# A change to a kernel

A Trainium2 kernel in raw Bass. Each change is traced through the code before it is run; then its result is given, and at the end why.

## The inputs

From the reference program:

~~~python
D_MODEL = 1024
BATCH = 1
SEQ = 1024
DEPTH = 1
DEC_BATCH = 8
DEC_SEQ = 4
PAST_LEN = 4096
PAGE_SIZE = 128
HEAD_DIM = 64
N_GROUPS = 3
HEADS_PER_GROUP = 4
N_HEADS = N_GROUPS * HEADS_PER_GROUP
D_ATT = N_HEADS * HEAD_DIM
D_ATT_OUT = HEADS_PER_GROUP * HEAD_DIM
WINDOWS = (128, 512, 2048)
DILATIONS = (1, 4, 16)
C_CONV = D_MODEL
CONV_WIDTH = 31
D_FF = -(-8 * D_MODEL // (3 * 256)) * 256
N_IN = 3 * D_ATT + 2 * C_CONV + 2 * D_MODEL
RMS_EPS = 1e-6
LN_EPS = 1e-5
NEG_INF = -1e30
ATT_SCALE = HEAD_DIM ** -0.5
kernel_name = "dilated_window_conformer_conv_gated_hybrid_step"
_drawn_inputs = setup_inputs
def setup_inputs(seed: int = 0) -> dict:
    key = jax.random.key(seed)
    ks = jax.random.split(key, 24)
    f32 = jnp.float32
    nrm = lambda k, shape, scale: jax.random.normal(k, shape, f32) * scale
    lens = [min(w, PAST_LEN) for w in WINDOWS]
    return {
        "x_prompt": nrm(ks[0], (BATCH, SEQ, D_MODEL), 1.0),
        "x_sample": nrm(ks[1], (DEC_BATCH, DEC_SEQ, D_MODEL), 1.0),
        "cache_kv_w128": nrm(ks[2], (DEPTH, DEC_BATCH, lens[0], 2, HEADS_PER_GROUP, HEAD_DIM), 1.0),
        "cache_kv_w512": nrm(ks[3], (DEPTH, DEC_BATCH, lens[1], 2, HEADS_PER_GROUP, HEAD_DIM), 1.0),
        "cache_kv_w2048": nrm(ks[4], (DEPTH, DEC_BATCH, lens[2], 2, HEADS_PER_GROUP, HEAD_DIM), 1.0),
        "state_conv": nrm(ks[5], (DEPTH, DEC_BATCH, CONV_WIDTH - 1, C_CONV), 0.5),
        "norm_mix_w": 1.0 + nrm(ks[6], (DEPTH, D_MODEL), 0.02),
        "w_in": nrm(ks[7], (DEPTH, D_MODEL, N_IN), D_MODEL ** -0.5),
        "q_norm_w": 1.0 + nrm(ks[8], (DEPTH, HEAD_DIM), 0.02),
        "k_norm_w": 1.0 + nrm(ks[9], (DEPTH, HEAD_DIM), 0.02),
        "w_att": nrm(ks[10], (DEPTH, D_ATT_OUT, D_MODEL), D_ATT_OUT ** -0.5),
        "conv_w": nrm(ks[11], (DEPTH, CONV_WIDTH, C_CONV), CONV_WIDTH ** -0.5),
        "conv_b": nrm(ks[12], (DEPTH, C_CONV), 0.02),
        "conv_ln_w": 1.0 + nrm(ks[13], (DEPTH, C_CONV), 0.02),
        "conv_ln_b": nrm(ks[14], (DEPTH, C_CONV), 0.02),
        "w_conv_out": nrm(ks[15], (DEPTH, C_CONV, D_MODEL), C_CONV ** -0.5),
        "w_out": nrm(ks[16], (DEPTH, D_MODEL, D_MODEL), D_MODEL ** -0.5),
        "norm_ffn_w": 1.0 + nrm(ks[17], (DEPTH, D_MODEL), 0.02),
        "w_gate_up": nrm(ks[18], (DEPTH, D_MODEL, 2 * D_FF), D_MODEL ** -0.5),
        "w_down": nrm(ks[19], (DEPTH, D_FF, D_MODEL), D_FF ** -0.5),
    }
def setup_inputs(seed=0):
    import zlib
    import numpy as np
    out = dict(_drawn_inputs(seed))
    spreads = {}
    factors = {'q_norm_w': 8.0,
     'k_norm_w': 3.685,
     'conv_b': 4.033,
     'conv_ln_w': 6.61,
     'conv_ln_b': 8.0,
     'norm_ffn_w': 4.034}
    for name, (base, spread) in spreads.items():
        noise = np.random.default_rng([zlib.crc32(name.encode()), seed]).standard_normal(out[name].shape)
        drawn = base * np.exp(spread * noise) if base else spread * noise
        out[name] = __import__('jax').numpy.asarray(drawn.astype(out[name].dtype))
    for name, factor in factors.items():
        out[name] = (out[name] * factor).astype(out[name].dtype)
    return out
~~~

## The kernel

This version passes the check below. Parts that the changes do not touch are left out, as marked.

~~~python
from contextlib import ExitStack
import concourse.bass as bass
from concourse import mybir
F32 = mybir.dt.float32
F32R = mybir.dt.float32r
ALU = mybir.AluOpType
ACT = mybir.ActivationFunctionType
AX_X = mybir.AxisListType.X
ds = bass.ds
P = 128
D = 1024
SEQ = 1024
DEC_B, DEC_S = 8, 4
NS = DEC_B * DEC_S
T = SEQ + NS
NCH = 3
CH = T // NCH
PC2 = SEQ - 2 * CH
KT = D // P
HD = 64
NG, NH = 3, 4
GW = NH * HD
DATT = NG * GW
WIN = (128, 512, 2048)
DIL = (1, 4, 16)
CW = 31
HIST = CW - 1
SEG = HIST + DEC_S
ULEN = HIST + SEQ + DEC_B * SEG
DFF = 2816
FT = DFF // P
SCALE = HD ** -0.5
RMS_EPS, LN_EPS = 1e-6, 1e-5
NEG = -1e30
OFF_Q = 0
OFF_UA = 3 * DATT
OFF_UB = OFF_UA + D
OFF_GA = OFF_UB + D
OFF_GB = OFF_GA + D
# ... lines 40 to 46 left out
NIT = FT // 2
NJOBS = FFN0 + 6 * NIT
# ... lines 49 to 52 left out
FREED_BY_ACT = KT
TAPS_GLU = 13
TAPS_QKV = 9
V_B, V_LW, V_LB, V_NF = CW, CW + 1, CW + 2, CW + 3
NVEC = CW + 4
SW = 256 + 8
def build(nc, a):
# ... lines 60 to 62 left out
    def at(name, shape, dt, offset):
        return nc.alloc_sbuf_tensor_at(name, shape, dt, offset=offset)
    def perm(name, shape, dt=F32):
        n = 4
        for s in shape[1:]:
            n *= s
        t = at(name, shape, dt, cursor[0])
        cursor[0] += (n + 31) // 32 * 32
        return t
    ident = perm("ident", [P, P])
# ... lines 73 to 76 left out
    smask = perm("smask", [P, NG, 2 * P])
    vec = perm("vec", [P, KT, NVEC])
    qkw = perm("qkw", [P, 2])
# ... lines 80 to 86 left out
    REG = KT * T * 4
    S1, S2, S3, S4, S5 = (R0 + i * REG for i in range(5))
    xhi = at("xhi", [P, KT, T], F32R, S1)
    xlo = at("xlo", [P, KT, T], F32R, S2)
    conv = at("conv", [P, KT, T], F32, S3)
    misc = S4
    zt = [at(f"zt{i}", [P, T], F32, misc + i * T * 4) for i in range(2)]
    sg = at("sg", [P, T], F32, misc + 2 * T * 4)
    sqb = at("sqb", [P, T], F32, misc + 3 * T * 4)
    rsb = at("rsb", [P, T], F32, misc + 4 * T * 4)
    U0 = misc + 5 * T * 4
    u = at("u", [P, KT, ULEN], F32, U0)
    utail = at("utail", [P, KT, NS], F32, misc + 2 * T * 4)
    urow = at("urow", [HIST, D], F32, U0 + KT * ULEN * 4 + 4096)
    urows = at("urows", [NS, D], F32, U0 + KT * ULEN * 4 + 8192)
    sprod = at("sprod", [P, DEC_B, DEC_S, CW], F32, U0 + KT * ULEN * 4)
    xtok = at("xtok", [P, KT + 1, D], F32, S3)
    wb = at("wb", [P, D], F32, S3 + 9 * D * 4)
    vrow = at("vrow", [P, D], F32, S3 + 10 * D * 4)
    srow = at("srow", [P, 2, D], F32, S3 + 11 * D * 4)
    assert S3 + 13 * D * 4 <= U0
    junk = at("junk", [P, D], F32, U0 + KT * ULEN * 4)
    qk = at("qk", [P, NG, 4, T], F32, S1)
    vt = [at(f"vt{i}", [P, 2, T], F32, S1 + (12 + 2 * i) * T * 4) for i in range(2)]
    othi = at("othi", [P, 2, T], F32R, S1 + 12 * T * 4)
    otlo = at("otlo", [P, 2, T], F32R, S1 + 14 * T * 4)
    o12 = at("o12", [P, 2, KT, SW], F32, S1)
    cur2 = [S4]
    def reg(name, shape, dt=F32):
        n = 4
        for x in shape[1:]:
            n *= x
        t = at(name, shape, dt, cur2[0])
        cur2[0] += (n + 31) // 32 * 32
        return t
# ... lines 122 to 159 left out
    aclo = [at(f"aclo{i}", [P, 2, T], F32R, S4 + (4 + 2 * i) * T * 4) for i in range(2)]
    sil = [at(f"sil{i}", [P, T], F32, S5 + i * T * 4) for i in range(2)]
    ytok = [at(f"ytok{i}", [P, D], F32, S5 + i * D * 4) for i in range(4)]
    ps = ctx.enter_context(nc.psum_tensor("ps", [P, 8, 512], F32))
    def sem(name):
        return ctx.enter_context(nc.semaphore(name))
    s_const = sem("s_const")
    s_ut, s_urow = sem("s_ut"), sem("s_urow")
    s_x = [sem(f"s_x{t}") for t in range(KT + 1)]
    s_ss, s_rs, s_xs, s_tr, s_ahi, s_alo = (sem(n) for n in ("s_ss", "s_rs", "s_xs", "s_tr", "s_ahi", "s_alo"))
    s_vt, s_vec, s_stt, s_stu, s_pad = (sem(n) for n in ("s_vt", "s_vec", "s_stt", "s_stu", "s_pad"))
    s_raw = [sem(f"s_raw{i}") for i in range(2)]
    s_hi, s_lo, s_pe = sem("s_hi"), sem("s_lo"), sem("s_pe")
    s_z = [sem(f"s_z{i}") for i in range(2)]
    s_zfd = [sem(f"s_zfd{i}") for i in range(2)]
    s_zfa = [sem(f"s_zfa{i}") for i in range(2)]
    s_sig, s_conv = sem("s_sig"), sem("s_conv")
# ... lines 177 to 190 left out
        sem(n) for n in ("s_prod", "s_sc", "s_row", "s_rowT", "s_rowt", "s_snew", "s_prow", "s_pexp", "s_ppT", "s_ptr", "s_pv", "s_kcf"))
# ... lines 192 to 197 left out
        sem(n) for n in ("s_xT", "s_xte", "s_x1c", "s_sqj", "s_sqs", "s_r2", "s_r2s", "s_n", "s_nhi", "s_nlo"))
# ... lines 199 to 202 left out
    def job_use(n):
        if n < ATT0:
            return n
        if n < CO0:
            return Z_ATT0 + 4 * (n - ATT0) + 3
        if n < FFN0 + 4:
            return Z_CO0 + n - CO0
        if n >= NJOBS - 2:
            return Z_FFN0 + 12 * NIT - (8 if n == NJOBS - 2 else 4) + 3
        k, i = (n - FFN0 - 4) % 6, (n - FFN0 - 4) // 6
        return Z_FFN0 + 4 + 12 * i + (0, 1, 2, 3, 7, 11)[k]
    def finished(eng, n):
        use = job_use(n)
        eng.wait_ge(s_z[use % 2], NCH * (use // 2 + 1))
    ATT_BLOCKS = [(g, b) for g in range(NG) for b in range(KT)]
    NB = len(ATT_BLOCKS)
    def two_key_blocks(g, b):
        return (g == 0 and b > 0) or (g == 1 and b % 2 == 1)
    KV_MOVES = []
# ... lines 222 to 224 left out
    MOVES = [(g, mv) for g in range(NG) for mv in KV_MOVES[g] + [("s", 0), ("s", 1)]]
    w_in = a["w_in"][0]
    scr_z = a["scr_z"]
    def win_cols(c0):
        return w_in[:, ds(c0, P)].rearrange("(k p) f -> p k f", p=P)
    scr_q, scr_o = a["scr_q"], a["scr_o"]
    NOUT_C = 1 + DEC_B + 1 + 4 + 16 + NG * DEC_B
    NCACHE = 2 * DEC_B + 4 * DEC_B + 1
    def tile_cols(w, c0):
        return w[0][:, ds(c0, P)].rearrange("(k p) f -> p k f", p=P)
    def att_half(h):
        return a["w_att"][0][:, h * 512:(h + 1) * 512].rearrange("(k p) f -> p k f", p=P)
    def down_half(i, h):
        return a["w_down"][0][ds(i * (2 * P), 2 * P), h * 512:(h + 1) * 512].rearrange("(k p) f -> p k f", p=P)
    def z(s, c):
        return ps[:, 3 * s + c, 0:CH]
    def cols(c):
        return slice(c * CH, (c + 1) * CH)
    def permuted(g, dst, src, c):
        d = DIL[g]
        n = CH if c < 2 else PC2
        if d == 1:
            return [(dst[:, cols(c)], src)]
        to = dst[:, 0:SEQ].rearrange("p (r i) -> p i r", r=d)[:, c * CH // d:(c * CH + n) // d, :]
        pairs = [(to, src[:, 0:n].rearrange("p (i r) -> p i r", r=d))]
        if c == 2:
            pairs.append((dst[:, SEQ:T], src[:, PC2:CH]))
        return pairs
    block = ctx.enter_context(nc.Block())
    @block.sync
    def _(sp):
        def load(slot, src, wait_lo=None):
            if wait_lo is not None:
                sp.wait_ge(s_lo, wait_lo)
            k = src.shape[1]
            sp.dma_start(raw[slot][:, :].rearrange("p (k f) -> p k f", k=k), src).then_inc(s_raw[slot], 16)
        for t in range(KT):
            sp.dma_start(xtok[:, t, :], a["x_prompt"][0, t * P:(t + 1) * P, :]).then_inc(s_x[t], 16)
            if t == 0:
                sp.dma_start(wb[:, :], a["norm_mix_w"].partition_broadcast(P).rearrange("q a d -> q (a d)")).then_inc(s_const, 16)
                sp.dma_start(ident[:, :], a["c_ident"]).then_inc(s_const, 16)
        sp.dma_start(xtok[0:NS, KT, :], a["x_sample"].rearrange("b s d -> (b s) d")).then_inc(s_x[KT], 16)
        sp.dma_start(vrow[0:CW, :], a["conv_w"][0]).then_inc(s_const, 16)
        for i, n in enumerate(("conv_b", "conv_ln_w", "conv_ln_b", "norm_ffn_w")):
            sp.dma_start(vrow[CW + i:CW + i + 1, :], a[n]).then_inc(s_const, 16)
        for h in range(2):
            sp.dma_start(srow[0:4 * HIST, h, :], a["state_conv"][0, 4 * h:4 * h + 4].rearrange("b r c -> (b r) c")).then_inc(s_const, 16)
        for t_, n_ in ((headmean, "c_headmean"), (allmean, "c_allmean"), (band, "c_band"), (pair, "c_pair")):
            sp.dma_start(t_[:, :], a[n_]).then_inc(s_const, 16)
        sp.dma_start(smask[:, :, :], a["c_smask"]).then_inc(s_const, 16)
        load(0, win_cols(OFF_UA))
        load(1, win_cols(OFF_UB))
        with nc.allow_non_contiguous_dma(reason="128 weights"):
            for i, n in enumerate(("q_norm_w", "k_norm_w")):
                for h in range(2):
                    sp.dma_start(qkw[HD * h:HD * h + HD, i:i + 1], a[n].rearrange("a d -> d a")).then_inc(s_const, 16)
        with sp.Fori(1, KT) as j:
            load(0, win_cols(j * P + OFF_UA), 2 * j - 1)
            load(1, win_cols(j * P + OFF_UB), 2 * j)
        def store(m):
            n = m - QKV0
            if n < 6 * NG:
                sp.wait_ge(s_ztd, NCH * (n + 1))
            else:
                sp.wait_ge(s_zta, NCH * (n - 6 * NG + 1))
            sp.dma_start(scr_z[n], zt[m % 2][:, :]).then_inc(s_zst[m % 2], 16)
# ... lines 291 to 306 left out
        for i in range(2):
            sp.wait_ge(s_zst[i], 16 * (ATT0 - QKV0) // 2)
            sp.wait_ge(s_z[i], NCH * (ATT0 // 2))
        def load_v(g):
            if g == 2:
                sp.wait_ge(s_vfree, 1)
            sp.dma_start(vt[g % 2][:, :, :], scr_z[6 * g + 4:6 * g + 6].rearrange("n p t -> p n t")).then_inc(s_vin[g % 2], 16)
# ... lines 314 to 316 left out
        sp.wait_ge(s_urow, 1)
        sp.dma_start(a["conv_prompt"][0, 0], urow[0:HIST, :]).then_inc(s_out, 16)
        sp.wait_ge(s_urow, 2)
        for b in range(DEC_B):
            sp.dma_start(a["conv_sample"][0, b, HIST - DEC_S:HIST, :], urows[DEC_S * b:DEC_S * b + DEC_S, :]).then_inc(s_out, 16)
        for g in range(NG):
            n = len(KV_MOVES[g]) + 2
# ... lines 324 to 333 left out
            else:
                for r in range(16):
                    sp.dma_start(out[r:SEQ:16, :], rows[HD * (r % 2):HD * (r % 2) + HD, r // 2, :]).then_inc(s_out, 16)
            for b in range(DEC_B):
                sp.dma_start(a[f"kv_sample{g}"][0, b, WIN[g] - DEC_S:WIN[g]].rearrange("t k h d -> t (k h d)"),
# ... lines 339 to 363 left out
        def cache_tile(n, kind, g, b):
            c = a[("cache_kv_w128", "cache_kv_w512", "cache_kv_w2048")[g]][0, b, :, kind].rearrange("t h d -> t (h d)")
            if n >= 4:
                if n - 4 < NG * DEC_B:
                    sp.wait_ge(s_prod, n - 4 + 1)
                else:
                    sp.wait_ge(s_kcf, n - 4 - NG * DEC_B + 1)
            if g == 0:
                sp.dma_start(kc[n % 4][:, 0, :], c).then_inc(s_kc[n % 4], 16)
            else:
                sp.dma_start(kc[n % 4][:, :, :], c.rearrange("(i r) d -> i r d", r=DIL[g])[:, 0:DEC_S, :]).then_inc(s_kc[n % 4], 16)
# ... lines 375 to 383 left out
        def gate_load(n):
            if n >= 2:
                if n - 2 < KT:
                    sp.wait_ge(s_zfd[(n - 2) % 2], NCH * (GATE0 // 2 + (n - 2) // 2 + 1))
                else:
                    sp.wait_ge(s_zfd[(n - 2) % 2], NCH * (GATE0 // 2 + (n - 2) // 2 + 1))
            else:
                sp.wait_ge(s_oTl, 6)
            src = 6 * NG + (2 * n if n < KT else 2 * (n - KT) + 1)
            sp.dma_start(sgs[n % 2][:, :], scr_z[src]).then_inc(s_sgs[n % 2], 16)
        def xj_load(j):
            if j >= 2:
                sp.wait_ge(s_xT, 3 * (j - 1))
            sp.dma_start(xj[j % 2][:, 0:KT, :], a["x_prompt"][0, :, j * P:(j + 1) * P].rearrange("(t p) f -> p t f", p=P)).then_inc(s_xj[j % 2], 16)
            sp.dma_start(xj[j % 2][0:NS, KT, :], a["x_sample"].rearrange("b s d -> (b s) d")[:, j * P:(j + 1) * P]).then_inc(s_xj[j % 2], 16)
# ... lines 399 to 426 left out
        for t in range(KT + 1):
# ... lines 428 to 430 left out
            dst = a["y_prompt"][0, t * P:(t + 1) * P, :] if t < KT else a["y_sample"].rearrange("b s d -> (b s) d")
            sp.dma_start(dst, ytok[t % 4][0:n, :]).then_inc(s_yst[t % 4], 16)
        for i in range(4):
            sp.wait_ge(s_yst[i], 16 * ((KT + 1 + 3 - i) // 4))
# ... lines 435 to 437 left out
    def _(pool):
        for g, name in enumerate(("cache_kv_w128", "cache_kv_w512", "cache_kv_w2048")):
            keep = WIN[g] - DEC_S
            for b in range(DEC_B):
                src = a[name][0, b, DEC_S:WIN[g]].rearrange("t k h d -> t (k h d)")
                dst = a[f"kv_sample{g}"][0, b, 0:keep].rearrange("t k h d -> t (k h d)")
                if g == 2:
                    for q in range(4):
                        pool.wait_ge(s_lo, FFN0 + 1 + (4 * b + q) * 2)
                        r = slice(q * keep // 4, (q + 1) * keep // 4)
                        pool.dma_start(dst[r, :], src[r, :]).then_inc(s_cache, 16)
                else:
                    pool.wait_ge(s_lo, (4 if g else 2) * b + 3)
                    pool.dma_start(dst, src).then_inc(s_cache, 16)
        pool.dma_start(a["conv_sample"][0, :, 0:HIST - DEC_S, :], a["state_conv"][0, :, DEC_S:HIST, :]).then_inc(s_cache, 16)
    NC0 = 2 + 5 + 2 + 1 + 4 + 4
    @block.tensor
    def _(pe):
        def split_products(out, w, k, rhs_hi, rhs_lo, first, last):
            wh, wl = w
            pe_mm = nc.tensor.matmul
            pe_mm(out, wh, rhs_hi, start=first, stop=False)
            pe_mm(out, wh, rhs_lo, start=False, stop=False)
            return pe_mm(out, wl, rhs_hi, start=False, stop=last)
        def wk(slot, k):
            return (whi[slot][:, k * P:(k + 1) * P], wlo[slot][:, k * P:(k + 1) * P])
        pe.wait_ge(s_const, 16 * NC0)
        for t in range(KT + 1):
            n = P if t < KT else NS
            pe.wait_ge(s_xs, t + 1)
            for h in range(2):
                grp = 2 * t + h
                if grp >= 4:
                    pe.wait_ge(s_alo, grp - 3)
                for k in range(4):
                    mm = nc.tensor.transpose(ps[:, grp % 4, k * n:(k + 1) * n],
                                             xtok[0:n, t, (4 * h + k) * P:(4 * h + k + 1) * P], ident[0:n, 0:n])
                mm.then_inc(s_tr, 1)
        for k in range(KT):
            mm = nc.tensor.transpose(ps[:, 4, k * NVEC:(k + 1) * NVEC], vrow[0:NVEC, k * P:(k + 1) * P], ident[0:NVEC, 0:NVEC])
        mm.then_inc(s_vt, 1)
        hn = 4 * HIST
        for k in range(KT):
            if k >= 2:
                pe.wait_ge(s_stu, k - 1)
            for h in range(2):
                mm = nc.tensor.transpose(ps[:, 5 + k % 2, h * hn:(h + 1) * hn], srow[0:hn, h, k * P:(k + 1) * P], ident[0:hn, 0:hn])
            mm.then_inc(s_stt, 1)
        def tile_job(slot, n, rhs_hi, rhs_lo, free=None, after=None):
            pe.wait_ge(s_lo, n + 1)
            for c in range(NCH):
                if free:
                    pe.wait_ge(free[0][slot], free[1] + c)
                for k in range(KT):
                    mm = split_products(z(slot, c), wk(slot, k), k, rhs_hi[:, k, cols(c)], rhs_lo[:, k, cols(c)], k == 0, k == KT - 1)
                mm.then_inc(s_z[slot], 1)
                if after:
                    after(c)
        pe.wait_ge(s_alo, 2 * (KT + 1))
        pe.wait_ge(s_stu, KT)
        for s in range(2):
            tile_job(s, s, xhi, xlo)
        with pe.Fori(1, KT) as j:
            for s in range(2):
                tile_job(s, 2 * j + s, xhi, xlo, (s_zfd, NCH * j - (NCH - 1)))
        with pe.Fori(0, NG) as g:
            for i in range(6):
                def mean_squares(c, i=i):
                    q = NCH * (i - 1) + c
                    pe.wait_ge(s_sq, 12 * g + (q + 1))
                    if q >= 2:
                        pe.wait_ge(s_sqrt, 12 * g + (q - 1))
                    nc.tensor.matmul(ps[:, 6 + q % 2, 0:CH], headmean[:, :], sqb[:, cols(c)], start=True, stop=True).then_inc(s_ssr, 1)
                tile_job(i % 2, 6 * g + (QKV0 + i), xhi, xlo, (s_zfd, 3 * NCH * g + (NCH * (QKV0 // 2 + i // 2 - 1) + 1)),
                         after=mean_squares if 1 <= i <= 4 else None)
# ... lines 513 to 540 left out
        for n, (g, mv) in enumerate(MOVES):
# ... lines 542 to 561 left out
            if mv == ("s", 1):
                nc.tensor.drain().then_inc(s_vfree, 1)
        def scores(n):
            g, b = ATT_BLOCKS[n]
            if n >= 2:
                pe.wait_ge(s_max, n - 1)
            w = 2 * P if two_key_blocks(g, b) else P
            k0 = (b + 1) * P - w
            for h in range(NH):
                r = slice(HD * (h % 2), HD * (h % 2) + HD)
                mm = nc.tensor.matmul(ps[:, 2 * (n % 2) + h % 2, (h // 2) * 256:(h // 2) * 256 + w], qk[r, g, h // 2, b * P:(b + 1) * P],
                                      qk[r, g, 2 + h // 2, k0:k0 + w], start=True, stop=True)
            mm.then_inc(s_S, 1)
        def turn_probs(n):
            g, b = ATT_BLOCKS[n]
            pe.wait_ge(s_P, n + 1)
            if n >= 1:
                pe.wait_ge(s_pta, n)
                pe.wait_ge(s_ptd, n)
            two = two_key_blocks(g, b)
            for x in range(2 if two else 1):
                for h in range(NH):
                    to = ps[:, 4 + x, h * P:(h + 1) * P] if two else ps[:, 4 + h // 2, (h % 2) * P:(h % 2 + 1) * P]
                    mm = nc.tensor.transpose(to, pb[:, n % 2, h, x * P:(x + 1) * P], ident[:, :])
            mm.then_inc(s_PT, 1)
        def weighted_sums(n):
            g, b = ATT_BLOCKS[n]
            pe.wait_ge(s_pta, n + 1)
            pe.wait_ge(s_ptd, n + 1)
            if n >= 2:
                pe.wait_ge(s_Oe, n - 1)
            nk = 2 if two_key_blocks(g, b) else 1
            for h in range(NH):
                for x in range(nk):
                    mm = nc.tensor.matmul(ps[:, 6 + n % 2, h * HD:(h + 1) * HD], pt[:, n % 2, x * NH + h, :],
                                          kv[:, g, b + 1 - nk + x, 1, h * HD:(h + 1) * HD], start=x == 0, stop=x == nk - 1)
            mm.then_inc(s_O, 1)
# ... lines 599 to 664 left out
        def turn_x(j, c):
            r = 3 * j + c
            if r >= 2:
                pe.wait_ge(s_xte, r - 1)
            if c == 0:
                pe.wait_ge(s_xj[j % 2], 32 * (j // 2 + 1))
            for x in range(4 if c < 2 else 1):
                n = P if c < 2 else NS
                mm = nc.tensor.transpose(ps[:, 6 + r % 2, x * P:x * P + n], xj[j % 2][0:n, 4 * c + x, :], ident[0:n, 0:n])
            mm.then_inc(s_xT, 1)
# ... lines 675 to 681 left out
        for c in range(NCH):
            if c == 2:
                pe.wait_ge(s_r2s, 1)
            nc.tensor.matmul(ps[:, 6 + c % 2, 0:CH], allmean[:, :], sqs[:, cols(c)], start=True, stop=True).then_inc(s_r2, 1)
        def down(i, n, zn, b, half):
            pe.wait_ge(s_lo, n + 1)
            for j in range(4):
                s = j % 2
                for c in range(NCH):
                    pe.wait_ge(s_zfd[s], NCH * zn + (NCH * (j // 2 - FREED_BY_ACT - 1) + c + 1))
                    for k in range(2):
                        w0 = k * 512 + j * P
                        mm = split_products(z(s, c), (whi[half][:, w0:w0 + P], wlo[half][:, w0:w0 + P]), k,
                                            achi[b][:, k, cols(c)], aclo[b][:, k, cols(c)], k == 0, k == 1)
                    mm.then_inc(s_z[s], 1)
        pe.wait_ge(s_nlo, KT)
        for t in range(4):
# ... lines 699 to 720 left out
    def _(act):
        def split_hi(slot, n, z2, first=False):
            act.wait_ge(s_raw[slot], 16 * z2 + 16)
            if isinstance(n, int) and n >= 2:
                finished(act, n - 2)
            elif not first:
                act.wait_ge(s_z[slot], NCH * z2)
            nc.scalar.copy(whi[slot][:, :], raw[slot][:, :]).then_inc(s_hi, 1)
        act.wait_ge(s_pad, 1)
        def stats(t):
            n = P if t < KT else NS
            act.wait_ge(s_x[t], 16)
            act.activation(junk[0:n, :], xtok[0:n, t, :], ACT.Square, accum_out=ss[0:n, t:t + 1])
            act.drain()
            act.activation(rs9[0:n, t:t + 1], ss[0:n, t:t + 1], ACT.Sqrt, bias=eps[0:n, 0:1], scale=1.0 / D).then_inc(s_rs, 1)
        def evac(t):
            n = P if t < KT else NS
            for h in range(2):
                act.wait_ge(s_tr, 2 * t + h + 1)
                act.copy(xhi[:, 4 * h:4 * h + 4, t * P:t * P + n],
                         ps[:, (2 * t + h) % 4, 0:4 * n].rearrange("p (k n) -> p k n", k=4)).then_inc(s_ahi, 1)
        for t in range(KT + 2):
            if t <= KT:
                stats(t)
            if t == 1:
                split_hi(0, 0, 0, first=True)
                split_hi(1, 1, 0, first=True)
            if t >= 1:
                evac(t - 1)
        def glu_sigmoid(j, first=False):
            split_hi(0, 2 * j + 2, j + 1)
            for c in range(NCH):
                act.wait_ge(s_z[1], NCH * j + (c + 1))
                if not first:
                    act.wait_ge(s_zfd[0], NCH * j + (c + 1 - NCH))
                act.activation(sg[:, cols(c)], z(1, c), ACT.Sigmoid).then_inc(s_sig, 1)
            split_hi(1, 2 * j + 3, j + 1)
        glu_sigmoid(0, first=True)
        with act.Fori(1, KT) as j:
            glu_sigmoid(j)
        for g in range(NG):
            for i in range(6):
                m = QKV0 + 6 * g + i
                s = m % 2
                for c in range(NCH):
                    if 1 <= i <= 4:
                        q = 12 * g + NCH * (i - 1) + c
                        act.wait_ge(s_ssr, q + 1)
                        if i > 1:
                            act.wait_ge(s_ztd, NCH * (m - 2 - QKV0) + c + 1)
                        act.activation(rsb[:, cols(c)], ps[:, 6 + q % 2, 0:CH], ACT.Sqrt, bias=eps[:, 0:1]).then_inc(s_sqrt, 1)
                    act.wait_ge(s_z[s], NCH * (m // 2) + c + 1)
                    if i < 4:
                        act.activation(sqb[:, cols(c)], z(s, c), ACT.Square).then_inc(s_sq, 1)
                split_hi(s, m + 2, m // 2 + 1)
        for j in range(KT):
            for s in range(2):
                m = GATE0 + 2 * j + s
                split_hi(s, m + 2, m // 2 + 1)
                for c in range(NCH):
                    act.wait_ge(s_z[s], NCH * (m // 2) + c + 1)
                    act.wait_ge(s_zst[s], 16 * ((m - QKV0) // 2))
                    act.activation(zt[s][:, cols(c)], z(s, c), ACT.Sigmoid).then_inc(s_zta, 1)
                    act.drain().then_inc(s_zfa[s], 1)
        act.wait_ge(s_ut, 1)
        act.copy(urow[:, :].rearrange("p (a b) -> p a b", a=2), ps[0:HIST, 0:2, :]).then_inc(s_urow, 1)
        act.wait_ge(s_ut, 2)
        act.copy(urows[:, :].rearrange("p (a b) -> p a b", a=2), ps[0:NS, 2:4, :]).then_inc(s_urow, 1)
# ... lines 789 to 796 left out
        for c in range(NCH):
            act.activation(lrs[:, cols(c)], ps[:, 4 + c, 0:CH], ACT.Sqrt, bias=eps[:, 1:2]).then_inc(s_ln["root"], 1)
        for k in range(KT):
            act.wait_ge(s_ln["norm"], k + 1)
            act.activation(conv[:, k, :], conv[:, k, :], ACT.Silu, bias=vec[:, k, V_LB:V_LB + 1], scale=vec[:, k, V_LW:V_LW + 1]).then_inc(s_ln["act"], 1)
        def move_out(eng, n, sem_):
            g, mv = MOVES[n]
# ... lines 804 to 819 left out
        def exps(n):
            g, b = ATT_BLOCKS[n]
            act.wait_ge(s_max, n + 1)
            w = 2 * P if two_key_blocks(g, b) else P
            row = o0[:, b, :] if g == 0 else ob[:, n % 4, :]
            for h in range(NH):
                last = act.activation(pb[:, n % 2, h, 0:w], pb[:, n % 2, h, 0:w], ACT.Exp, bias=nmx[:, n % 2, h:h + 1], scale=SCALE,
                                      accum_out=row[:, GW + NH + h:GW + NH + h + 1])
            last.then_inc(s_P, 1)
        def probs_out(n):
            g, b = ATT_BLOCKS[n]
            act.wait_ge(s_PT, n + 1)
            if n >= 2:
                act.wait_ge(s_O, n - 1)
            if two_key_blocks(g, b):
                act.copy(pt[:, n % 2, NH:2 * NH, :], ps[:, 5, :].rearrange("p (h q) -> p h q", h=NH)).then_inc(s_pta, 1)
            else:
                act.copy(pt[:, n % 2, 2:NH, :], ps[:, 5, 0:2 * P].rearrange("p (h q) -> p h q", h=2)).then_inc(s_pta, 1)
        def outputs(n):
            g, b = ATT_BLOCKS[n]
            act.wait_ge(s_O, n + 1)
            row = o0[:, b, :] if g == 0 else ob[:, n % 4, :]
            act.copy(row[:, 0:GW], ps[:, 6 + n % 2, 0:GW]).then_inc(s_Oe, 1)
# ... lines 843 to 872 left out
        for j in range(KT):
            for c in range(NCH):
                act.wait_ge(s_ht, NCH * j + c + 1)
                act.copy(hhi[:, j, cols(c)], ht[j % 2][:, cols(c)]).then_inc(s_hhi, 1)
            split_hi(j % 2, CO0 + j + 2, (CO0 + j + 2) // 2)
        def x_out(j, c):
            r = 3 * j + c
            act.wait_ge(s_xT, r + 1)
            if j >= 1:
                act.wait_ge(s_x1, NCH * j)
            n = 512 if c < 2 else NS
            act.copy(xtj[:, c * 512:c * 512 + n], ps[:, 6 + r % 2, 0:n]).then_inc(s_xte, 1)
# ... lines 885 to 892 left out
        for c in range(NCH):
            act.wait_ge(s_r2, c + 1)
            act.activation(sqs[:, cols(c)], ps[:, 6 + c % 2, 0:CH], ACT.Sqrt, bias=eps[:, 0:1]).then_inc(s_r2s, 1)
        for k in range(KT):
            act.wait_ge(s_n, k + 1)
            act.copy(nhi[:, k, :], ht[k % 2][:, :]).then_inc(s_nhi, 1)
        def ffn_up(e, n0, cc, after_first=True):
            for t in range(2):
                for c in range(NCH):
                    act.wait_ge(s_z[0], cc["z0"] + (NCH * t + c + 1))
                    if after_first:
                        act.wait_ge(s_alo2, cc["q"] + (NCH * (t - 2) + c + 1))
                    act.activation(sil[t][:, cols(c)], z(0, c), ACT.Silu).then_inc(s_sil, 1)
                split_at(0, n0 + 2 * t + 2, cc["r"] + (t + 1), cc["z0"] + NCH * (t + 1), 0)
                for c in range(NCH):
                    act.wait_ge(s_gt, cc["q"] + (NCH * t + c + 1))
                    act.copy(achi[e][:, t, cols(c)], sil[t][:, cols(c)]).then_inc(s_ahi2, 1)
                split_at(1, n0 + 2 * t + 3, cc["r"] + (t + 1), cc["z0"] + NCH * (t + 1), 1)
        def split_at(slot, n, r, zc, zs):
            act.wait_ge(s_raw[slot], 16 * r + 16)
            act.wait_ge(s_z[zs], zc)
            nc.scalar.copy(whi[slot][:, :], raw[slot][:, :]).then_inc(s_hi, 1)
        ffn_up(0, FFN0, {"z0": NCH * (Z_FFN0 // 2), "q": 0, "r": FFN0 // 2}, after_first=False)
        with act.Fori(0, (NIT - 1) // 2) as ii:
# ... lines 917 to 930 left out
    def _(dve):
        V = nc.vector
        def split_lo(slot, n, z2):
            dve.wait_ge(s_hi, n + 1)
            V.tensor_tensor(wlo[slot][:, :], raw[slot][:, :], whi[slot][:, :].bitcast(F32), ALU.subtract).then_inc(s_lo, 1)
        V.memset(eps[:, 0:1], RMS_EPS)
        V.memset(eps[:, 1:2], LN_EPS)
        V.memset(u[:, :, 0:HIST], 0.0).then_inc(s_pad, 1)
        dve.wait_ge(s_const, 16 * NC0)
        def scale(t):
            n = P if t < KT else NS
            dve.wait_ge(s_rs, t + 1)
            V.reciprocal(rs9[0:n, t:t + 1], rs9[0:n, t:t + 1])
            dve.drain()
            V.scalar_tensor_tensor(xtok[0:n, t, :], xtok[0:n, t, :], rs9[0:n, t:t + 1], wb[0:n, :], ALU.mult, ALU.mult).then_inc(s_xs, 1)
        def evac(t):
            n = P if t < KT else NS
            for h in range(2):
                dve.wait_ge(s_ahi, 2 * t + h + 1)
                dst = slice(t * P, t * P + n)
                V.tensor_tensor(xlo[:, 4 * h:4 * h + 4, dst], ps[:, (2 * t + h) % 4, 0:4 * n].rearrange("p (k n) -> p k n", k=4),
                                xhi[:, 4 * h:4 * h + 4, dst].bitcast(F32), ALU.subtract).then_inc(s_alo, 1)
        for t in range(KT + 2):
            if t <= KT:
                scale(t)
            if t == 2:
                split_lo(0, 0, 0)
                split_lo(1, 1, 0)
            if t >= 1:
                evac(t - 1)
        dve.wait_ge(s_vt, 1)
        V.tensor_copy(vec[:, :, :], ps[:, 4, 0:KT * NVEC].rearrange("p (k v) -> p k v", k=KT)).then_inc(s_vec, 1)
        for k in range(KT):
            dve.wait_ge(s_stt, k + 1)
            V.tensor_copy(u[:, k, HIST + SEQ:].rearrange("p (b r) -> p b r", b=DEC_B)[:, :, 0:HIST],
                          ps[:, 5 + k % 2, 0:DEC_B * HIST].rearrange("p (b r) -> p b r", b=DEC_B)).then_inc(s_stu, 1)
        def tap(k, tau):
            dve.drain()
            dst, src, w = conv[:, k, 0:SEQ], u[:, k, tau:tau + SEQ], vec[:, k, tau:tau + 1]
            if tau == 0:
                return V.tensor_scalar(dst, src, w, vec[:, k, V_B:V_B + 1], ALU.mult, ALU.add)
            return V.scalar_tensor_tensor(dst, src, w, dst, ALU.mult, ALU.add)
        for j in range(KT):
            split_lo(0, 2 * j + 2, j + 1)
            for c in range(NCH):
                dve.wait_ge(s_sig, NCH * j + c + 1)
                dve.wait_ge(s_z[0], NCH * j + c + 1)
                n = CH if c < 2 else PC2
                last = V.tensor_tensor(u[:, j, HIST + c * CH:HIST + c * CH + n], z(0, c)[:, 0:n], sg[:, c * CH:c * CH + n], ALU.mult)
                if c == 2:
                    last = V.tensor_tensor(u[:, j, HIST + SEQ:].rearrange("p (b r) -> p b r", b=DEC_B)[:, :, HIST:SEG],
                                           z(0, c)[:, n:CH].rearrange("p (b s) -> p b s", b=DEC_B),
                                           sg[:, SEQ:T].rearrange("p (b s) -> p b s", b=DEC_B), ALU.mult)
                last.then_inc(s_zfd[0], 1)
                dve.drain().then_inc(s_zfd[1], 1)
            split_lo(1, 2 * j + 3, j + 1)
            for tau in range(TAPS_GLU):
                tap(j, tau)
        def qkv_out(m, c):
            g, i, s = (m - QKV0) // 6, (m - QKV0) % 6, m % 2
            if i < 4:
                dve.wait_ge(s_sqrt, 12 * g + NCH * i + c + 1)
                V.reciprocal(rsb[:, cols(c)], rsb[:, cols(c)])
                dve.drain()
            if m - QKV0 >= 2:
                dve.wait_ge(s_zst[s], 16 * ((m - QKV0) // 2))
            dve.wait_ge(s_z[s], NCH * (m // 2) + c + 1)
            for (dst, src), (_, r) in zip(permuted(g, zt[s], z(s, c), c), permuted(g, zt[s], rsb[:, cols(c)], c)):
                if i < 4:
                    last = V.scalar_tensor_tensor(dst, src, qkw[:, i // 2:i // 2 + 1], r, ALU.mult, ALU.mult)
                else:
                    last = V.tensor_copy(dst, src)
            last.then_inc(s_ztd, 1)
            dve.drain().then_inc(s_zfd[s], 1)
# ... lines 1005 to 1035 left out
        V.tensor_copy(utail[:, :, :].rearrange("p k (b s) -> p k b s", b=DEC_B),
                      u[:, :, HIST + SEQ:].rearrange("p k (b r) -> p k b r", b=DEC_B)[:, :, :, HIST:SEG]).then_inc(s_utail, 1)
        dve.wait_ge(s_ln["mean"], NCH)
        for k in range(KT):
# ... lines 1040 to 1068 left out
        def probs_in(n):
            g, b = ATT_BLOCKS[n]
            dve.wait_ge(s_PT, n + 1)
            if n >= 2:
                dve.wait_ge(s_O, n - 1)
            w = NH if two_key_blocks(g, b) else 2
            V.tensor_copy(pt[:, n % 2, 0:w, :], ps[:, 4, 0:w * P].rearrange("p (h q) -> p h q", h=w)).then_inc(s_ptd, 1)
# ... lines 1076 to 1122 left out
        def by_head(x):
            return x.rearrange("p t (h d) -> p t h d", h=NH)
# ... lines 1125 to 1144 left out
        def gated_a(j):
            for c in range(NCH):
                dve.wait_ge(s_sgs[j % 2], 16 * (j // 2 + 1))
                dve.wait_ge(s_z[j % 2], NCH * ((Z_ATT0 + j) // 2) + c + 1)
                V.tensor_tensor(ha[:, j, cols(c)], z(j % 2, c), sgs[j % 2][:, cols(c)], ALU.mult).then_inc(s_zfd[j % 2], 1)
# ... lines 1150 to 1195 left out
        def ffn_up(e, n0, cc):
            for t in range(2):
                split_lo(0, n0 + 2 * t + 2, 0)
                for c in range(NCH):
                    dve.wait_ge(s_sil, cc["q"] + (NCH * t + c + 1))
                    dve.wait_ge(s_z[1], cc["z0"] + (NCH * t + c + 1))
                    V.tensor_tensor(sil[t][:, cols(c)], z(1, c), sil[t][:, cols(c)], ALU.mult).then_inc(s_gt, 1)
                    dve.drain().then_inc(s_zfd[0], 1)
                    dve.drain().then_inc(s_zfd[1], 1)
                    dve.wait_ge(s_ahi2, cc["q"] + (NCH * t + c + 1))
                    V.tensor_tensor(aclo[e][:, t, cols(c)], sil[t][:, cols(c)], achi[e][:, t, cols(c)].bitcast(F32), ALU.subtract).then_inc(s_alo2, 1)
                split_lo(1, n0 + 2 * t + 3, 0)
        def ffn_down(half, z0):
            for j in range(4):
                s = j % 2
                for c in range(NCH):
                    dve.wait_ge(s_z[s], z0 + (NCH * (j // 2) + c + 1))
                    V.tensor_tensor(x1[:, 4 * half + j, cols(c)], x1[:, 4 * half + j, cols(c)], z(s, c), ALU.add).then_inc(s_zfd[s], 1)
# ... lines 1214 to 1234 left out
INPUTS = ["x_prompt", "x_sample", "cache_kv_w128", "cache_kv_w512", "cache_kv_w2048", "state_conv", "norm_mix_w", "w_in",
          "q_norm_w", "k_norm_w", "w_att", "conv_w", "conv_b", "conv_ln_w", "conv_ln_b", "w_conv_out", "w_out",
          "norm_ffn_w", "w_gate_up", "w_down"]
OUTS = [("y_prompt", (1, SEQ, D)), ("y_sample", (DEC_B, DEC_S, D))]
# ... lines 1239 to 1250 left out
    smask = np.zeros((P, NG, 2 * P))
# ... lines 1252 to 1257 left out
def kernel(**inputs):
# ... lines 1259 to 1265 left out
    for n, v in given.items():
        arrays[n] = v
        a[n] = nc.dram_tensor(n, v.shape, mybir.dt.from_np(v.dtype), kind="ExternalInput").ap()
    a["scr_z"] = nc.dram_tensor("scr_z", (ATT0 - QKV0, P, T), F32, kind="Internal").ap()
    a["scr_q"] = nc.dram_tensor("scr_q", (NG, 3, NS, GW), F32, kind="Internal").ap()
    a["scr_o"] = nc.dram_tensor("scr_o", (2, SEQ, SW), F32, kind="Internal").ap()
    for n, shape in OUTS:
        a[n] = nc.dram_tensor(n, shape, F32, kind="ExternalOutput").ap()
# ... lines 1274 to 1277 left out
~~~

## The check

Each version is built for the chip and then run in the instruction-level simulator with its race detector on. The run must end, and the outputs must be finite and agree with the reference within bounds. A version can fail by a data race, a semaphore race, a deadlock, NaN or inf, wrong values, a read of memory that it has not written, or a refusal by the build. The simulator fills memory that was never written with NaN and refuses most reads of bytes that still belong to an earlier tile.

## Change 1, to the kernel above

~~~diff
--- before.py
+++ after.py
@@ -91,9 +91,9 @@
     conv = at("conv", [P, KT, T], F32, S3)
     misc = S4
     zt = [at(f"zt{i}", [P, T], F32, misc + i * T * 4) for i in range(2)]
-    sg = at("sg", [P, T], F32, misc + 2 * T * 4)
+    sg = at("sg", [P, T], F32, misc + 4 * T * 4)
     sqb = at("sqb", [P, T], F32, misc + 3 * T * 4)
-    rsb = at("rsb", [P, T], F32, misc + 4 * T * 4)
+    rsb = at("rsb", [P, T], F32, misc + 2 * T * 4)
     U0 = misc + 5 * T * 4
     u = at("u", [P, KT, ULEN], F32, U0)
     utail = at("utail", [P, KT, NS], F32, misc + 2 * T * 4)
@@ -103,8 +103,8 @@
     xtok = at("xtok", [P, KT + 1, D], F32, S3)
     wb = at("wb", [P, D], F32, S3 + 9 * D * 4)
     vrow = at("vrow", [P, D], F32, S3 + 10 * D * 4)
-    srow = at("srow", [P, 2, D], F32, S3 + 11 * D * 4)
-    assert S3 + 13 * D * 4 <= U0
+    srow = at("srow", [P, 2, D], F32, U0 + KT * ULEN * 4 + D * 4)
+    assert S3 + 11 * D * 4 <= misc + 4 * T * 4 and U0 + KT * ULEN * 4 + 3 * D * 4 <= nc.sbuf_usable_end
     junk = at("junk", [P, D], F32, U0 + KT * ULEN * 4)
     qk = at("qk", [P, NG, 4, T], F32, S1)
     vt = [at(f"vt{i}", [P, 2, T], F32, S1 + (12 + 2 * i) * T * 4) for i in range(2)]
@@ -163,7 +163,7 @@
     ps = ctx.enter_context(nc.psum_tensor("ps", [P, 8, 512], F32))
     def sem(name):
         return ctx.enter_context(nc.semaphore(name))
-    s_const = sem("s_const")
+    s_const, s_wb, s_ident, s_mats, s_qkw = (sem(n) for n in ("s_const", "s_wb", "s_ident", "s_mats", "s_qkw"))
     s_ut, s_urow = sem("s_ut"), sem("s_urow")
     s_x = [sem(f"s_x{t}") for t in range(KT + 1)]
     s_ss, s_rs, s_xs, s_tr, s_ahi, s_alo = (sem(n) for n in ("s_ss", "s_rs", "s_xs", "s_tr", "s_ahi", "s_alo"))
@@ -261,24 +261,27 @@
         for t in range(KT):
             sp.dma_start(xtok[:, t, :], a["x_prompt"][0, t * P:(t + 1) * P, :]).then_inc(s_x[t], 16)
             if t == 0:
-                sp.dma_start(wb[:, :], a["norm_mix_w"].partition_broadcast(P).rearrange("q a d -> q (a d)")).then_inc(s_const, 16)
-                sp.dma_start(ident[:, :], a["c_ident"]).then_inc(s_const, 16)
+                sp.dma_start(wb[:, :], a["norm_mix_w"].partition_broadcast(P).rearrange("q a d -> q (a d)")).then_inc(s_wb, 16)
+                sp.dma_start(ident[:, :], a["c_ident"]).then_inc(s_ident, 16)
+            if t == 2:
+                load(0, win_cols(OFF_UA))
+                load(1, win_cols(OFF_UB))
         sp.dma_start(xtok[0:NS, KT, :], a["x_sample"].rearrange("b s d -> (b s) d")).then_inc(s_x[KT], 16)
         sp.dma_start(vrow[0:CW, :], a["conv_w"][0]).then_inc(s_const, 16)
         for i, n in enumerate(("conv_b", "conv_ln_w", "conv_ln_b", "norm_ffn_w")):
             sp.dma_start(vrow[CW + i:CW + i + 1, :], a[n]).then_inc(s_const, 16)
         for h in range(2):
             sp.dma_start(srow[0:4 * HIST, h, :], a["state_conv"][0, 4 * h:4 * h + 4].rearrange("b r c -> (b r) c")).then_inc(s_const, 16)
+        load(0, win_cols(P + OFF_UA), 1)
+        load(1, win_cols(P + OFF_UB), 2)
         for t_, n_ in ((headmean, "c_headmean"), (allmean, "c_allmean"), (band, "c_band"), (pair, "c_pair")):
-            sp.dma_start(t_[:, :], a[n_]).then_inc(s_const, 16)
-        sp.dma_start(smask[:, :, :], a["c_smask"]).then_inc(s_const, 16)
-        load(0, win_cols(OFF_UA))
-        load(1, win_cols(OFF_UB))
+            sp.dma_start(t_[:, :], a[n_]).then_inc(s_mats, 16)
+        sp.dma_start(smask[:, :, :], a["c_smask"]).then_inc(s_mats, 16)
         with nc.allow_non_contiguous_dma(reason="128 weights"):
             for i, n in enumerate(("q_norm_w", "k_norm_w")):
                 for h in range(2):
-                    sp.dma_start(qkw[HD * h:HD * h + HD, i:i + 1], a[n].rearrange("a d -> d a")).then_inc(s_const, 16)
-        with sp.Fori(1, KT) as j:
+                    sp.dma_start(qkw[HD * h:HD * h + HD, i:i + 1], a[n].rearrange("a d -> d a")).then_inc(s_qkw, 16)
+        with sp.Fori(2, KT) as j:
             load(0, win_cols(j * P + OFF_UA), 2 * j - 1)
             load(1, win_cols(j * P + OFF_UB), 2 * j)
         def store(m):
@@ -450,7 +453,8 @@
                     pool.wait_ge(s_lo, (4 if g else 2) * b + 3)
                     pool.dma_start(dst, src).then_inc(s_cache, 16)
         pool.dma_start(a["conv_sample"][0, :, 0:HIST - DEC_S, :], a["state_conv"][0, :, DEC_S:HIST, :]).then_inc(s_cache, 16)
-    NC0 = 2 + 5 + 2 + 1 + 4 + 4
+    NC0 = 5 + 2
+    TURN_BANKS = (6, 7, 2, 5)
     @block.tensor
     def _(pe):
         def split_products(out, w, k, rhs_hi, rhs_lo, first, last):
@@ -461,8 +465,7 @@
             return pe_mm(out, wl, rhs_hi, start=False, stop=last)
         def wk(slot, k):
             return (whi[slot][:, k * P:(k + 1) * P], wlo[slot][:, k * P:(k + 1) * P])
-        pe.wait_ge(s_const, 16 * NC0)
-        for t in range(KT + 1):
+        def turn_tokens(t):
             n = P if t < KT else NS
             pe.wait_ge(s_xs, t + 1)
             for h in range(2):
@@ -470,18 +473,41 @@
                 if grp >= 4:
                     pe.wait_ge(s_alo, grp - 3)
                 for k in range(4):
-                    mm = nc.tensor.transpose(ps[:, grp % 4, k * n:(k + 1) * n],
+                    mm = nc.tensor.transpose(ps[:, TURN_BANKS[grp % 4], k * n:(k + 1) * n],
                                              xtok[0:n, t, (4 * h + k) * P:(4 * h + k + 1) * P], ident[0:n, 0:n])
                 mm.then_inc(s_tr, 1)
+        def first_chunk(slot, c):
+            pe.wait_ge(s_lo, slot + 1)
+            pe.wait_ge(s_alo, 2 * min(KT + 1, ((c + 1) * CH + P - 1) // P))
+            for k in range(KT):
+                mm = split_products(z(slot, c), wk(slot, k), k, xhi[:, k, cols(c)], xlo[:, k, cols(c)], k == 0, k == KT - 1)
+            mm.then_inc(s_z[slot], 1)
+        pe.wait_ge(s_ident, 16)
+        for t in range(4):
+            turn_tokens(t)
+        first_chunk(0, 0)
+        turn_tokens(4)
+        first_chunk(1, 0)
+        turn_tokens(5)
+        turn_tokens(6)
+        first_chunk(0, 1)
+        turn_tokens(7)
+        first_chunk(1, 1)
+        turn_tokens(8)
+        first_chunk(0, 2)
+        first_chunk(1, 2)
+        pe.wait_ge(s_const, 16 * NC0)
         for k in range(KT):
-            mm = nc.tensor.transpose(ps[:, 4, k * NVEC:(k + 1) * NVEC], vrow[0:NVEC, k * P:(k + 1) * P], ident[0:NVEC, 0:NVEC])
+            mm = nc.tensor.transpose(ps[:, 6, k * NVEC:(k + 1) * NVEC], vrow[0:NVEC, k * P:(k + 1) * P], ident[0:NVEC, 0:NVEC])
         mm.then_inc(s_vt, 1)
         hn = 4 * HIST
         for k in range(KT):
             if k >= 2:
                 pe.wait_ge(s_stu, k - 1)
+            if k == 1:
+                pe.wait_ge(s_vec, 1)
             for h in range(2):
-                mm = nc.tensor.transpose(ps[:, 5 + k % 2, h * hn:(h + 1) * hn], srow[0:hn, h, k * P:(k + 1) * P], ident[0:hn, 0:hn])
+                mm = nc.tensor.transpose(ps[:, 7 - k % 2, h * hn:(h + 1) * hn], srow[0:hn, h, k * P:(k + 1) * P], ident[0:hn, 0:hn])
             mm.then_inc(s_stt, 1)
         def tile_job(slot, n, rhs_hi, rhs_lo, free=None, after=None):
             pe.wait_ge(s_lo, n + 1)
@@ -493,15 +519,13 @@
                 mm.then_inc(s_z[slot], 1)
                 if after:
                     after(c)
-        pe.wait_ge(s_alo, 2 * (KT + 1))
-        pe.wait_ge(s_stu, KT)
-        for s in range(2):
-            tile_job(s, s, xhi, xlo)
         with pe.Fori(1, KT) as j:
             for s in range(2):
                 tile_job(s, 2 * j + s, xhi, xlo, (s_zfd, NCH * j - (NCH - 1)))
         with pe.Fori(0, NG) as g:
             for i in range(6):
+                if i == 0:
+                    pe.wait_ge(s_mats, 16 * 5)
                 def mean_squares(c, i=i):
                     q = NCH * (i - 1) + c
                     pe.wait_ge(s_sq, 12 * g + (q + 1))
@@ -738,7 +762,7 @@
             for h in range(2):
                 act.wait_ge(s_tr, 2 * t + h + 1)
                 act.copy(xhi[:, 4 * h:4 * h + 4, t * P:t * P + n],
-                         ps[:, (2 * t + h) % 4, 0:4 * n].rearrange("p (k n) -> p k n", k=4)).then_inc(s_ahi, 1)
+                         ps[:, TURN_BANKS[(2 * t + h) % 4], 0:4 * n].rearrange("p (k n) -> p k n", k=4)).then_inc(s_ahi, 1)
         for t in range(KT + 2):
             if t <= KT:
                 stats(t)
@@ -936,7 +960,7 @@
         V.memset(eps[:, 0:1], RMS_EPS)
         V.memset(eps[:, 1:2], LN_EPS)
         V.memset(u[:, :, 0:HIST], 0.0).then_inc(s_pad, 1)
-        dve.wait_ge(s_const, 16 * NC0)
+        dve.wait_ge(s_wb, 16)
         def scale(t):
             n = P if t < KT else NS
             dve.wait_ge(s_rs, t + 1)
@@ -948,7 +972,7 @@
             for h in range(2):
                 dve.wait_ge(s_ahi, 2 * t + h + 1)
                 dst = slice(t * P, t * P + n)
-                V.tensor_tensor(xlo[:, 4 * h:4 * h + 4, dst], ps[:, (2 * t + h) % 4, 0:4 * n].rearrange("p (k n) -> p k n", k=4),
+                V.tensor_tensor(xlo[:, 4 * h:4 * h + 4, dst], ps[:, TURN_BANKS[(2 * t + h) % 4], 0:4 * n].rearrange("p (k n) -> p k n", k=4),
                                 xhi[:, 4 * h:4 * h + 4, dst].bitcast(F32), ALU.subtract).then_inc(s_alo, 1)
         for t in range(KT + 2):
             if t <= KT:
@@ -958,12 +982,13 @@
                 split_lo(1, 1, 0)
             if t >= 1:
                 evac(t - 1)
-        dve.wait_ge(s_vt, 1)
-        V.tensor_copy(vec[:, :, :], ps[:, 4, 0:KT * NVEC].rearrange("p (k v) -> p k v", k=KT)).then_inc(s_vec, 1)
-        for k in range(KT):
-            dve.wait_ge(s_stt, k + 1)
-            V.tensor_copy(u[:, k, HIST + SEQ:].rearrange("p (b r) -> p b r", b=DEC_B)[:, :, 0:HIST],
-                          ps[:, 5 + k % 2, 0:DEC_B * HIST].rearrange("p (b r) -> p b r", b=DEC_B)).then_inc(s_stu, 1)
+        def conv_params():
+            dve.wait_ge(s_vt, 1)
+            V.tensor_copy(vec[:, :, :], ps[:, 6, 0:KT * NVEC].rearrange("p (k v) -> p k v", k=KT)).then_inc(s_vec, 1)
+            for k in range(KT):
+                dve.wait_ge(s_stt, k + 1)
+                V.tensor_copy(u[:, k, HIST + SEQ:].rearrange("p (b r) -> p b r", b=DEC_B)[:, :, 0:HIST],
+                              ps[:, 7 - k % 2, 0:DEC_B * HIST].rearrange("p (b r) -> p b r", b=DEC_B)).then_inc(s_stu, 1)
         def tap(k, tau):
             dve.drain()
             dst, src, w = conv[:, k, 0:SEQ], u[:, k, tau:tau + SEQ], vec[:, k, tau:tau + 1]
@@ -984,8 +1009,12 @@
                 last.then_inc(s_zfd[0], 1)
                 dve.drain().then_inc(s_zfd[1], 1)
             split_lo(1, 2 * j + 3, j + 1)
+            if j == 0:
+                conv_params()
             for tau in range(TAPS_GLU):
                 tap(j, tau)
+        dve.wait_ge(s_qkw, 16 * 4)
+        dve.wait_ge(s_mats, 16 * 5)
         def qkv_out(m, c):
             g, i, s = (m - QKV0) // 6, (m - QKV0) % 6, m % 2
             if i < 4:
~~~

### Trace

1. Hunks in order.
- Layout: `sg` and `rsb` swap places in the `misc` strip.
- `srow` leaves S3+11·D·4 for the bytes after `junk`, with a new assert.
- Semaphores: `s_const` is divided into `s_const`, `s_wb`, `s_ident`, `s_mats` and `s_qkw`.
- SP: weight tiles 0 and 1 load after x tile 2, tiles 2 and 3 load before the matrices, and the `Fori` starts at 2.
- NC0 becomes 7, and `TURN_BANKS = (6, 7, 2, 5)` appears.
- PE: token transposes interleave with `first_chunk`. The parameter transposes follow in banks 6 and 7. The first two `tile_job`s and two waits go, and `s_mats` is waited in the QKV loop.
- ACT and DVE `evac` read `TURN_BANKS`. DVE waits `s_wb` first. `conv_params` moves into GLU j=0. DVE waits `s_qkw` and `s_mats` before QKV.

2. Layout in bytes from S3, with T·4 = 4224 and REG = 33792. `xtok` is 0..36864, `wb` 36864..40960, `vrow` 40960..45056. `rsb` is now 42240..46464, `sqb` 46464..50688, `sg` 50688..54912, and U0 = 54912. `sg` is written in GLU j=0, while `vrow` may still be unread. Do they meet? No: 45056 is below 50688. The old `sg` at 42240 would have met `vrow`.

3. `rsb` does overlap `vrow`. The first `rsb` write is ACT's Sqrt after `act.wait_ge(s_ssr, q + 1)`, with `s_ssr` raised by a QKV matmul that PE issues after the `vrow` transposes. The skill page on PSUM says matmuls start and complete in program order, so the signal follows those reads. `zt` (33792..42240) overlaps `xtok`, `wb` and `vrow`, but is first written in QKV.

4. `utail` now overlies `rsb` rather than `sg`. DVE writes `utail` after its `qkv_out` work and ACT's Sqrt writes feed those through `s_sqrt`. The last `rsb` use in a group is i=3, so it is finished by then. Some lines between are left out, but the printed users of both names are ordered.

5. `srow`: ULEN = 30+1024+272 = 1326, so `u` takes 42432 bytes. `junk` takes the next 4096, `srow` +4096..+12288. `junk`, written by `stats`, does not meet `srow`. The old `urows` starts at +8192 and is 4096 wide, so it ends at the same +12288: the high end does not grow. The limit is therefore met as far as the existing allocation met it. `urow` and `urows` overlap `srow` but ACT writes them only after `s_ut`, which PE raises later than the `srow` transposes. The first assert half holds: 45056 ≤ 50688.

6. Semaphore counts. `s_const`: `conv_w` 1, four vectors, two `srow` halves = 7 = NC0, 112. `s_wb` 16, `s_ident` 16. `s_mats`: four matrices and `smask` = 5, 80. `s_qkw`: 2×2 = 4, 64. Each multi-DMA wait is for the full total, so no partial count releases a reader. PE needs `headmean` first in `mean_squares`, after `pe.wait_ge(s_mats, 16 * 5)`, and later matrix users on PE follow in its queue. DVE waits `s_qkw` 64 before `qkv_out` reads `qkw`, and `s_mats` 80 before later mask work.

7. SP. `load(0, win_cols(P + OFF_UA), 1)` waits `s_lo` 1, meaning DVE has finished reading `raw[0]`, and ACT's copy came before that through `s_hi`. The second waits 2 for `raw[1]`. The loop at j=2 waits 3 and 4, at j=7 waits 13 and 14, the former values. Can SP block something that DVE needs to reach `s_lo` 1? DVE reaches `split_lo` at t=2 after scales 0 to 2 and evac 0, needing `wb`, `ident`, x tiles 0 to 2 and raw tiles. All are issued before this wait, and so are the remaining x tiles, `vrow` and `srow`.

8. `first_chunk` thresholds, CH = 352. c=0: (352+127)//128 = 3, `s_alo` 6, tokens 0..383. c=1: (704+127)//128 = 6, `s_alo` 12, tokens 0..767. c=2: 9, `s_alo` 18, all 1056. Each covers the columns read. `xhi` is ordered too, because DVE's `xlo` follows `s_ahi`. Weights: `s_lo` 1 or 2 for the slot.

9. Does the new PE order deadlock? Chunk (0,0) needs evac 2, which DVE does at t=3 after scale 3; PE has turned tokens 0 to 3. Chunk (0,1) needs evac 5, done in DVE's t=6 after scale 6; PE has turned tokens through 6. The last chunks need evac 8 after `turn_tokens(8)`. ACT and DVE wait for no `s_z` before finishing these evacuations, since the first `split_hi` calls carry `first=True`. No cycle here.

10. PSUM in the turning phase. Groups 0..3 use 6, 7, 2, 5; group 4 waits `s_alo` 1, which frees bank 6; group 14 waits 11, after group 10 used bank 2. Groups 16 and 17 use 6 and 7. The c=0 and c=1 results use banks 0, 3, 1, 4, never a turning bank. Does c=2 hit banks 2 and 5 while groups 14 and 15 are being read? `s_alo` 18 means both are read by DVE, and by ACT before it. Each product group restarts with `start=first`, as the skill page on PSUM requires for its bits.

11. Parameters. `vec` goes to bank 6 (8×35 = 280 columns), last read for group 16, inside `s_alo` 18. History k=0 uses bank 7 (240 columns), free after group 17. k=1 uses bank 6 and waits `s_vec` 1. k=2 uses bank 7 and waits `s_stu` 1; k=7 uses bank 6 and waits 6, which frees k=5's bank 6. The DVE index `7 - k % 2` agrees. While this runs, GLU reads banks 0 to 5, with no collision.

12. The removed `pe.wait_ge(s_stu, KT)`: who now guards banks 6 and 7 before `mean_squares`? GLU tile jobs write only banks 0 to 5. QKV chunks need late `s_zfd` values that DVE raises in GLU j=7, after `conv_params` in its own queue. That covers the k=6 and k=7 reads.

13. Is there a cycle around `conv_params`? DVE reaches it after `split_lo(1, 3, 1)`, which needs `s_hi` 4. ACT gives that after `finished` sees `s_z` at 3 for each slot and raw tiles 2 and 3 arrive, and these come from the six first chunks and the SP loads of step 7. PE then does its parameter transposes needing only `s_const`, `s_vec` and `s_stu`. Job 2 on PE needs `s_lo` 3 and `s_zfd[0]` 1, both already raised. The next ACT trip needs `s_z[0]` 6, from job 2. It closes. `whi` and `wlo` are overwritten only after `s_z` reaches 3 in their slot.

14. Moved writes in DVE. `conv_params` writes columns 0..29 of each sample segment; GLU j=0 wrote 30..33 of tile 0, disjoint. The first tap reads `vec` after `dve.drain()`. Taps write `conv[:, 0]` over `xtok`, whose PE reads precede the `s_z[0]` that DVE waited for; ACT's reads precede `s_rs`. Taps read `u` up to column 1054 exclusive, whose padding was set at the start.

15. Weighing. No fault is found. The riskiest accesses are chunk c=2 in banks 2 and 5, closed by `s_alo` 18, and the later use of banks 6 and 7, closed by `s_zfd` from GLU j=7. The residual doubt is left-out lines that might read a constant earlier or overlay the moved tiles. The forecast is a pass.

Verdict before the run: it passes the check (chance of passing: 90 in 100).

### Result

The version passed the check. It also gave the right result on a Trainium2 chip.

## Why change 1 passed

A near version failed with a data race:

~~~text
RaceCondition: Single-core race (core 0)
READ(vrow_81) without proper synchronization with prior op WRITE(sg_71) which is Activation instruction #40, but this READ is only synchronized with Activation instructions through #38.
Prior Instruction I-6047 : ACT Activation wait:S[s_z1]>=1 out=[dt.float32@sg_71_set:[[1056, 128], [1, 352]]] in=[dt.float32@ps_set+1536:[[4096, 128], [1, 352]], 0, 1, 0] func=ActivationFunctionType.Sigmoid  update:S[s_sig]++1
[cut]
~~~

From that version to this one:

~~~diff
--- before.py
+++ after.py
@@ -92,7 +92,7 @@
     misc = S4
     zt = [at(f"zt{i}", [P, T], F32, misc + i * T * 4) for i in range(2)]
-    sg = at("sg", [P, T], F32, misc + 2 * T * 4)
+    sg = at("sg", [P, T], F32, misc + 4 * T * 4)
     sqb = at("sqb", [P, T], F32, misc + 3 * T * 4)
-    rsb = at("rsb", [P, T], F32, misc + 4 * T * 4)
+    rsb = at("rsb", [P, T], F32, misc + 2 * T * 4)
     U0 = misc + 5 * T * 4
     u = at("u", [P, KT, ULEN], F32, U0)
@@ -104,6 +104,6 @@
     wb = at("wb", [P, D], F32, S3 + 9 * D * 4)
     vrow = at("vrow", [P, D], F32, S3 + 10 * D * 4)
-    srow = at("srow", [P, 2, D], F32, S3 + 11 * D * 4)
-    assert S3 + 13 * D * 4 <= U0
+    srow = at("srow", [P, 2, D], F32, U0 + KT * ULEN * 4 + D * 4)
+    assert S3 + 11 * D * 4 <= misc + 4 * T * 4 and U0 + KT * ULEN * 4 + 3 * D * 4 <= nc.sbuf_usable_end
     junk = at("junk", [P, D], F32, U0 + KT * ULEN * 4)
     qk = at("qk", [P, NG, 4, T], F32, S1)
~~~

The easiest place to break is `vrow`. `first_chunk` now runs before PE transposes `vrow`, so ACT can start the GLU Sigmoid into `sg` once `s_z[0]` has reached 3 (for `split_hi(0, 2, 1)` before it) and `s_z[1]` has reached 1, while `vrow` is still to be read.

Counted from S3, `vrow` is 40960..45056. With `sg` at `misc + 4 * T * 4` it fills 50688..54912, clear of it. `srow` formerly held 45056..53248 and would have met that new place. It now starts 4096 bytes after the end of `u`.

`rsb` takes 42240..46464, which does overlap `vrow`. Its first writer waits `s_ssr`, raised by a QKV matmul queued behind those transposes. The skill page on PSUM says matmuls start and complete in program order.

The near version kept `sg` at 42240. Its message names `WRITE(sg_71)`, ACT with `wait:S[s_z1]>=1`, against `READ(vrow_81)`; the reading instruction itself is cut, and the PE transpose of `vrow` is the likely one. In the kernel before the change all those transposes preceded the first weight product in PE's queue, so `s_z[1]` covered them.

The deciding rule comes from the message: a read and an overlapping write on different engines must be ordered by a wait. Only the layout lines differ between the two versions.

The trace in hindsight. The forecast was right. Step 2 decided it: it placed `vrow` at 40960..45056 and `sg` from 50688, and said the old `sg` at 42240 would have met `vrow`, which is the near version's race. Step 3 closed the remaining `rsb` overlap through `s_ssr`. Step 4 rested partly on left-out DVE lines before `utail`. Step 5 formed no SBUF total and leaned on `urows` already ending at +12288; the build settles the new assert. The pass also settles step 15's doubt about left-out lines for this check.

To carry over. When work is moved ahead of the last read of a setup buffer, compute the byte ranges of every buffer that the earlier work's consumers write, and check each overlap against the reader's new place in its queue.
